# A change to a kernel

A Trainium2 kernel in Tile. Each change is traced through the code before it is run; then its result is given, and at the end why.

## The inputs

From the reference program:

~~~python
D_MODEL = 1024
BATCH = 1
SEQ = 512
DEPTH = 1
CTX_LEN = 256
GRID_W = 64
N_MOD = 6
ADA_SCALE = 0.5
LN_EPS = 1e-5
DN_ALPHA = (2 * DEPTH) ** 0.25
DN_BETA = (8 * DEPTH) ** -0.25
SSD_HEADS = 8
SSD_HEAD_DIM = 64
SSD_INNER = SSD_HEADS * SSD_HEAD_DIM
SSD_GROUPS = 2
SSD_STATE = 128
SSD_CONV = 3
SSD_CHUNK = 128
SSD_XBC = SSD_INNER + 2 * SSD_GROUPS * SSD_STATE
RWKV_HEADS = 4
RWKV_HEAD_DIM = 64
RWKV_WIDTH = RWKV_HEADS * RWKV_HEAD_DIM
RWKV_DECAY_LORA = 64
RWKV_ICLR_LORA = 64
RWKV_GATE_LORA = 128
RWKV_COLS = 3 * RWKV_WIDTH + 2 * RWKV_DECAY_LORA + 2 * RWKV_ICLR_LORA + RWKV_GATE_LORA
RWKV_LNX_EPS = 64e-5
GLA_HEADS = 4
GLA_KEY_DIM = 32
GLA_VAL_DIM = 64
GLA_K_WIDTH = GLA_HEADS * GLA_KEY_DIM
GLA_V_WIDTH = GLA_HEADS * GLA_VAL_DIM
GLA_GATE_LORA = 16
GLA_GATE_NORMALIZER = 16.0
GLA_CHUNK = 16
MIX_WIDTH = SSD_INNER + RWKV_WIDTH + GLA_V_WIDTH
N_EXPERTS = 64
TOP_K = 8
N_GROUPS = 8
TOPK_GROUPS = 4
EXPERT_DIM = 256
SHARED_DIM = 256
ROUTED_SCALE = 2.5
def setup_inputs(seed=0):
    out = dict(first_inputs(seed))
    for name, value in second_inputs(seed + 1).items():
        if name != "x":
            out[name + "_2"] = value
    return out
def setup_inputs(seed=0):
    import zlib
    import numpy as np
    out = dict(_drawn_inputs(seed))
    spreads = {}
    factors = {'ssd_conv_b': 3.512,
     'ssd_d': 3.195,
     'rwkv_w2': 3.695,
     'rwkv_a0': 6.4,
     'rwkv_kk': 2.67,
     'rwkv_lnx_w': 3.084,
     'rwkv_lnx_b': 4.662,
     'gla_norm_w': 2.88,
     'g_subln_2': 3.53,
     'g_ffn_2': 2.874,
     'g_final_2': 2.796}
    for name, (base, spread) in spreads.items():
        noise = np.random.default_rng([zlib.crc32(name.encode()), seed]).standard_normal(out[name].shape)
        drawn = base * np.exp(spread * noise) if base else spread * noise
        out[name] = jnp.asarray(drawn.astype(out[name].dtype))
    for name, factor in factors.items():
        out[name] = (out[name] * factor).astype(out[name].dtype)
    return out
~~~

## The kernel

This version passes the check below. Parts that the changes do not touch are left out, as marked.

~~~python
import math
from collections import deque
from contextlib import ExitStack
import numpy as np
import concourse.bacc as bacc
import concourse.bass as bass
import concourse.tile as tile
from concourse import mybir
from concourse._compat import with_exitstack
from concourse.bass_utils import run_bass_kernel_spmd
F32 = mybir.dt.float32
F32R = mybir.dt.float32r
# ... lines 13 to 16 left out
OP = mybir.AluOpType
AX = mybir.AxisListType
PSUM = bass.MemoryType.PSUM
DRAM = bass.MemoryType.DRAM
P = 128
D = 1024
KT = D // P
T = 512
TC = 256
TA = T + TC
NT = T // P
NTA = TA // P
NCH = TA // 64
LN_EPS = 1e-5
# ... lines 31 to 34 left out
def bc(ap, n):
    return ap.unsqueeze(len(ap.shape)).to_broadcast(list(ap.shape) + [n])
class Kernel:
# ... lines 38 to 44 left out
    def pool(self, name, bufs=1, space=None, ctx=None, side=None):
# ... lines 46 to 69 left out
    def ln_stats(self, pool, x, eps, tag):
        nc = self.nc
        st = pool.tile([P, 2, 6], F32, tag=tag + "st", name=tag + "st")
# ... lines 73 to 76 left out
        rs = pool.tile([P, 1], F32, tag=tag + "rs", name=tag + "rs")
        self.rstd(rs, mv[:, 1:2], 1.0, eps)
        return mv[:, 0:1], rs
    def consts(self):
# ... lines 81 to 88 left out
        self.identb = cp.tile([P, P], BF16, name="identb")
        nc.vector.tensor_copy(self.identb, self.ident)
        self.identr = cp.tile([P, P], F32R, name="identr")
# ... lines 92 to 124 left out
    def ada_chunk(self, n, wt, m, rows):
        nc = self.nc
        pm = (self.sm if rows == 2 else self.acc)(f"adap{n}")
# ... lines 128 to 132 left out
    def ada_first(self, loaded, chunks):
        nc = self.nc
        for n in chunks:
# ... lines 136 to 139 left out
            pv = pc[:, :8].rearrange("p (j r) -> p r j", r=2)
# ... lines 141 to 145 left out
    def ada_rest(self, chunks, w):
        nc = self.nc
        for n in chunks:
            m = self.ada_chunk(n, *self.ada_load(n, w), 1)
            which, half = n // 2, n % 2
# ... lines 151 to 153 left out
    def make_u(self, rest, prep, each):
        nc, I = self.nc, self.I
        V, G = nc.vector, nc.gpsimd
# ... lines 157 to 159 left out
        with ExitStack() as cx:
# ... lines 161 to 164 left out
            with ExitStack() as c2:
                aw = self.pool("adaw", bufs=2, ctx=c2)
                def load(*ts):
                    for t in ts:
                        src = I["ctx"][0, t * P:(t + 1) * P, :] if t < 2 else I["x"][0, (t - 2) * P:(t - 1) * P, :]
# ... lines 170 to 176 left out
                for t in (2, 3, 4, 5, 0, 1):
                    mu, rs = self.ln_stats(lp, lns[t], LN_EPS, "ln")
                    V.tensor_scalar(lns[t], lns[t], mu, rs, OP.subtract, OP.mult)
                def turn(k):
                    for (t0, n, r) in ((2, 4, 0), (0, 2, 1)):
                        pt = self.sm(f"ut{k}_{t0}")
                        for j in range(n):
                            nc.tensor.transpose(pt[:, j * P:(j + 1) * P], lns[t0 + j][:, k * P:(k + 1) * P], self.ident)
                        w = n * P
                        uf = lp.tile([P, 512], F32, tag="uf", name=f"uf{k}_{t0}", bufs=4)[:, :w]
                        sc, sh = self.sc1[:, r, k:k + 1], self.sh1[:, r, k:k + 1]
                        if n == 4:
                            V.tensor_scalar(uf, pt[:, :w], sc, sh, OP.mult, OP.add)
                        else:
                            nc.scalar.activation(uf, pt[:, :w], AF.Identity, bias=sh, scale=sc)
                        h, l = self.uh[:, k, t0 * P:t0 * P + w], self.ul[:, k, t0 * P:t0 * P + w]
                        nc.scalar.copy(h, uf)
                        (G if n == 2 else V).tensor_tensor(l, uf, h.bitcast(F32), OP.subtract)
                    each(k)
# ... lines 196 to 227 left out
    def toks(self, w, j, n, t, name, out=None):
        h, l = w
        pm = self.acc(name)[:, :n] if out is None else out
# ... lines 231 to 234 left out
    def project(self, cx, cs, rest):
# ... lines 236 to 285 left out
        nc.scalar.activation(self.gdr, self.gdr, AF.Tanh, scale=0.5)
# ... lines 287 to 293 left out
        with ExitStack() as cx:
            xp = self.pool("xp", bufs=2, ctx=cx)
            for g in range(4):
                w = self.wgran(5 + g, f"wx{g}")
                xsT = None
                for m in range(2):
                    j = g * 2 + m
                    if g < 2:
                        if m == 0:
                            xsT = xp.tile([P, 2, TA], F32, tag="xsT", name=f"xsT{g}", bufs=1)
                        dst = xsT[:, m]
                    else:
                        dst = self.bmT[:, m] if g == 2 else self.cmT[:, m]
# ... lines 307 to 342 left out
        nc.scalar.activation(dx, x, AF.Copy, scale=self.omx[:, j:j + 1])
# ... lines 344 to 365 left out
    def to_tok(self, dst, feats, n):
        nc = self.nc
        for t in range(0, n, 2):
            pt = self.sm("tt")
# ... lines 370 to 374 left out
    def ssd(self):
        nc = self.nc
        V, G = nc.vector, nc.gpsimd
        FWD, BWD = [0, 1, 2, 3, 4, 5], [1, 0, 5, 4, 3, 2]
        with ExitStack() as cx:
# ... lines 380 to 391 left out
            pv = pa[:, :96].rearrange("p (d t h) -> p d t h", d=2, t=NTA)
# ... lines 393 to 426 left out
            for t in range(2, NTA):
                xt = t - 2
                ts_, xs_ = slice(t * P, (t + 1) * P), slice(xt * P, (xt + 1) * P)
# ... lines 430 to 433 left out
                for d, tri in ((0, self.triu), (1, self.tril)):
# ... lines 435 to 440 left out
                    S = s2.tile([P, 8, P], F32, tag=f"sc{d}", name=f"sc{d}{t}")
                    for g in range(2):
                        pl = self.sm(f"seg{t}{d}{g}").rearrange("p (h l) -> p h l", l=P)
# ... lines 444 to 460 left out
                for d in range(2):
                    po = self.sm(f"yo{t}{d}")
# ... lines 463 to 471 left out
    def rms_groups(self, pool, dst, y, group, w, tag, gate=None):
# ... lines 473 to 478 left out
        ss = pool.tile([P, g], F32, tag=tag + "s", name=tag + "s")
# ... lines 480 to 487 left out
    def cums(self, pool, src, d, tag):
        nc = self.nc
        L = pool.tile([P, TA], F32, tag=tag + "L", name=tag + "L")
        E = pool.tile([P, TA], F32, tag=tag + "E", name=tag + "E")
        tot = pool.tile([P, NCH], F32, tag=tag + "T", name=tag + "T")
# ... lines 493 to 502 left out
    def gla(self):
        nc = self.nc
        V, G = nc.vector, nc.gpsimd
        FWD, BWD = [0, 1, 2, 3, 4, 5], [1, 0, 5, 4, 3, 2]
        with ExitStack() as cx:
# ... lines 508 to 519 left out
            for d, order in ((0, FWD), (1, BWD)):
# ... lines 521 to 531 left out
                L, E, tot = self.cums(gp, g, d, "gc")
# ... lines 533 to 558 left out
                for t in order:
                    pt = self.sm(f"gkt{d}{t}")[:, :P]
# ... lines 561 to 563 left out
                    st = g2.tile([P, 2, 256], F32, tag="gst", name=f"gsts{d}{t}")
                    for c in ((0, 1) if d == 0 else (1, 0)):
# ... lines 566 to 570 left out
                        if prev is None:
                            S = st[:, c]
                        else:
                            S = gp.tile([P, 256], F32, tag=f"gS{d}", name=f"gS{d}{t}{c}", bufs=11)
                            V.scalar_tensor_tensor(S, prev, dc[:, 2 * t + c:2 * t + c + 1], st[:, c], OP.mult, OP.add)
                        prev = S
            for t in range(2, NTA):
                xt = t - 2
                po = self.sm(f"go{t}")[:, :256].rearrange("p (h v) -> p h v", v=64)
                sc = []
                for d in range(2):
                    kc, qx, qq = qs[d]
                    for h in range(4):
                        hs = slice(h * 32, h * 32 + 32)
                        G.tensor_copy(qcs[d][hs, h], qx[hs, xt * P:(xt + 1) * P])
                    pl = self.sm(f"gsc{t}{d}").rearrange("p (h i) -> p h i", i=P)
                    nc.tensor.matmul(pl, kc[:, xt * P:(xt + 1) * P], qcs[d], start=True, stop=True)
                    S = g2.tile([P, 4, P], F32, tag=f"gs{d}", name=f"gss{t}{d}")
# ... lines 589 to 604 left out
    def rwkv(self):
        nc, I = self.nc, self.I
        V, G = nc.vector, nc.gpsimd
        ORDER = ([0, 1, 2, 3, 4, 5], [1, 0, 5, 4, 3, 2])
        pc = self.pcol
        with ExitStack() as cx:
            rp = self.rp = self.pool("rw", ctx=cx)
            w2 = self.w2 = rp.tile([P, 256], F32, name="w2")
# ... lines 613 to 620 left out
            V.tensor_scalar(self.omka, pc[:, PC["ka"]:PC["ka"] + 2], -1.0, 1.0, OP.mult, OP.add)
# ... lines 622 to 648 left out
            S = []
# ... lines 650 to 672 left out
    def rwkv_first(self, d, t, n):
        nc = self.nc
        V, G = nc.vector, nc.gpsimd
# ... lines 676 to 680 left out
        for X, O, sg_ in ((Q, QA, -1.0), (K, KA, 1.0)):
            for h in range(2):
                hs = slice(h * 64, h * 64 + 64)
# ... lines 684 to 702 left out
        V, G = nc.vector, nc.gpsimd
# ... lines 704 to 717 left out
    def rwkv_prep(self, d, t):
        nc = self.nc
        V, G = nc.vector, nc.gpsimd
# ... lines 721 to 723 left out
        ts_ = slice(t * P, (t + 1) * P)
        isx = t >= 2
        sh = [P, 2, P]
        tile_ = lambda tag, bufs=None: r2.tile(sh, F32, tag=f"{tag}{d}", name=f"{tag}{d}{t}", **({"bufs": bufs} if bufs else {}))
# ... lines 728 to 741 left out
        L, E = tile_("L", 1), tile_("E", 1)
# ... lines 743 to 751 left out
        nc.scalar.activation(dC, tot, AF.Exp, scale=-EC)
        ex = tile_("ex", 1)
        nc.scalar.activation(ex, L, AF.Exp, scale=EC)
        kd = tile_("kd", 1)
        for m in range(2):
            V.tensor_scalar(kd[:, m], a[:, m], pc[:, PC["ka"] + m:PC["ka"] + m + 1], self.omka[:, m:m + 1], OP.mult, OP.add)
# ... lines 758 to 771 left out
        nc.scalar.activation(E, E, AF.Exp, scale=-EC)
# ... lines 773 to 779 left out
    def rwkv_step(self, d, t, n, ready, S):
        nc = self.nc
        V, G = nc.vector, nc.gpsimd
# ... lines 783 to 796 left out
        pt = heads(ps("T0"))
# ... lines 798 to 830 left out
        hv = lambda ap: ap.rearrange("p m (h k) -> p (m h) k", h=2)
# ... lines 832 to 845 left out
        for h in range(2):
            hs = slice(h * 64, h * 64 + 64)
            for m in range(2):
                j = 2 * m + h
                for c in range(2):
                    cs = slice(c * 64, c * 64 + 64)
                    pm, pg = pmg[c][hs, 0, m], pmg[c][hs, 1, m]
# ... lines 853 to 859 left out
            py = ps("py")[:, :256].rearrange("p (m i) -> p m i", m=2)
# ... lines 861 to 878 left out
        for c in ((0, 1) if d == 0 else (1, 0)):
# ... lines 880 to 888 left out
            S = Sn
# ... lines 890 to 892 left out
    def rwkv_out(self, xt, y, ks, g2w, r2):
        nc = self.nc
        V, G = nc.vector, nc.gpsimd
# ... lines 896 to 908 left out
        st = r2.tile([P, 4, 6], F32, tag="gst", name=f"rst{xt}")
# ... lines 910 to 914 left out
        rs = r2.tile([P, 4], F32, tag="grs", name=f"rrs{xt}")
# ... lines 916 to 924 left out
    def transpose_split(self, h, l, srcs):
# ... lines 926 to 929 left out
        for k0 in range(0, KT, per):
            pt = self.sm("tsp")
# ... lines 932 to 934 left out
            pv = pt[:, :per * w].rearrange("p (k t) -> p k t", k=per)
            self.split(h[:, k0:k0 + per], l[:, k0:k0 + per], pv)
    def rowvec(self, pool, name, ap):
        t = pool.tile([P, ap.shape[-1]], F32, name=name)
        self.nc.sync.dma_start(t, ap.to_broadcast([P, ap.shape[-1]]))
        return t
    def normalize(self, pool, dst, src, tag):
        V = self.nc.vector
        mu, rs = self.ln_stats(pool, src, LN_EPS, tag)
        nb = pool.tile([P, 1], F32, tag=tag + "nb", name=tag + "nb")
        V.scalar_tensor_tensor(nb, mu, -1.0, rs, OP.mult, OP.mult)
        self.nc.scalar.activation(dst, src, AF.Identity, bias=nb, scale=rs)
# ... lines 947 to 951 left out
    def granule(self, kind, dt, n, name):
        q = self.free[kind]
        q.append(q.popleft())
        pool, tag = q[-1]
        return pool.tile([P, 2048], dt, tag=tag, name=name + kind, bufs=1)[:, :n]
    def load(self, src, name):
        raw = self.granule("r", F32, src.shape[-1], name)
        self.nc.sync.dma_start(raw, src)
# ... lines 960 to 965 left out
    def gran(self, src, name):
        return self.parts(self.load(src, name))
    def mix_out(self, cx, shared, begin):
        nc, I = self.nc, self.I
        V, G = nc.vector, nc.gpsimd
# ... lines 971 to 988 left out
        rw = r2.tile([P, D], F32, tag="hr", name="rw", bufs=1)[:, :512].rearrange("p (k n) -> p k n", k=KT)
# ... lines 990 to 992 left out
        self.hT = [None] * NT
        def out(t, *gs_):
            for g in gs_:
                gs = slice(g * 256, g * 256 + 256)
                pm = self.acc(f"wo{g}{t}")[:, :256]
                for k in range(KT):
                    c = slice(k * 256, k * 256 + 256)
                    self.mm3(pm, yT[t][0][:, k], yT[t][1][:, k], w[g][0][:, c], w[g][1][:, c], k == 0, k == KT - 1)
                tm = r2.tile([P, 256], F32, tag="mt", name=f"mt{g}{t}")
                V.tensor_tensor(tm, pm, g1b[:, gs], OP.mult)
                V.scalar_tensor_tensor(self.x[:, t, gs], self.x[:, t, gs], ALPHA, tm, OP.mult, OP.add)
        hs = [None] * NT
        def norm(t):
# ... lines 1006 to 1009 left out
            h = hs[t] = r2.tile([P, D], F32, tag="hr", name=f"h{t}", bufs=1)
# ... lines 1011 to 1014 left out
        def turn(t):
            self.hT[t] = [hp.tile([P, KT, P], F32R, tag=f"T{i}{t}", name=f"h{i}{t}") for i in range(2)]
            self.transpose_split(self.hT[t][0], self.hT[t][1], [hs[t]])
            self.route(t, r2, rb, rh, rl)
# ... lines 1019 to 1025 left out
        turn(0)
        norm(1)
        out(3, 1, 2, 3)
        turn(1)
        norm(2)
        shared(0)
        turn(2)
        norm(3)
        shared(1)
        turn(3)
# ... lines 1036 to 1038 left out
    def route(self, t, r2, rb, rh, rl):
        V = self.nc.vector
        E = 64
        pm = self.sm(f"rt{t}")[:, :E]
        for k in range(KT):
            self.mm3(pm, self.hT[t][0][:, k], self.hT[t][1][:, k], rh[:, k], rl[:, k], k == 0, k == KT - 1)
        s = r2.tile([P, E], F32, tag="s", name=f"s{t}")
        sel = r2.tile([P, E], F32, tag="sel", name=f"sel{t}")
        self.nc.scalar.activation(s, pm, AF.Sigmoid)
# ... lines 1048 to 1062 left out
        V.tensor_tensor(sel3, sel3, bc(gm[:, 0], 8), OP.mult)
        V.tensor_tensor(sel3, sel3, bc(gm[:, 1], 8), OP.add)
# ... lines 1065 to 1067 left out
        mask = self.mask[:, t]
        V.tensor_scalar(mask, sel, 1e30, None, OP.is_equal)
        pp = self.sm(f"pl{t}")[:, :E]
        for j in range(t):
            self.nc.tensor.matmul(pp, self.ones, self.mask[:, j], start=(j == 0), stop=False)
        self.nc.tensor.matmul(pp, self.triu, mask, start=(t == 0), stop=True)
        V.tensor_tensor(self.place[:, t], pp, mask, OP.mult)
        wts = r2.tile([P, E], F32, tag="wt", name=f"wts{t}")
        sm = r2.tile([P, 1], F32, tag="sm", name=f"sum{t}")
        V.tensor_tensor(wts, s, mask, OP.mult)
        V.tensor_reduce(sm, wts, AX.X, OP.add)
        V.reciprocal(sm, sm)
        V.tensor_scalar(wts, wts, sm, 2.5, OP.mult, OP.mult)
        for i in range(1, 4):
            part = self.tok[:, t, :, i]
            V.tensor_copy(part, wts)
            if i < 3:
                V.tensor_tensor(wts, wts, part, OP.subtract)
    def select(self, pool, dst, wt, places, toks, name):
# ... lines 1087 to 1095 left out
        nc.vector.tensor_copy(dst, ps[:, :1])
        nc.vector.tensor_reduce(wt, ps[:, 1:], AX.X, OP.add)
    def hidden(self, name, gr, ep, xh, xl):
        nc = self.nc
        pg = self.acc(name + "gu")
        for k in range(KT):
            c = slice(k % 4 * 512, k % 4 * 512 + 512)
            self.mm3(pg, xh[:, k], xl[:, k], gr[k // 4][0][:, c], gr[k // 4][1][:, c], k == 0, k == KT - 1)
        hid = ep.tile([P, 256], F32, tag="hid", name=name + "hid")
        nc.scalar.activation(hid, pg[:, :256], AF.Silu)
        nc.vector.tensor_tensor(hid, hid, pg[:, 256:], OP.mult)
        return hid
    def down(self, name, g2, ep, hid, put):
        nc = self.nc
        h2, l2 = [g.rearrange("p (k n) -> p k n", k=2) for g in g2]
        pt = self.sm(name + "ht")[:, :256].rearrange("p (k t) -> p k t", k=2)
        for k in range(2):
            nc.tensor.transpose(pt[:, k], hid[:, k * P:(k + 1) * P], self.ident)
        th = ep.tile([P, 2, P], F32R, tag="th", name=name + "th")
        tl = ep.tile([P, 2, P], F32R, tag="tl", name=name + "tl")
        self.split(th, tl, pt)
        for half in range(2):
            py = self.acc(name + f"y{half}")
            hs = slice(half * 512, half * 512 + 512)
            for k in range(2):
                self.mm3(py, th[:, k], tl[:, k], h2[:, k, hs], l2[:, k, hs], k == 0, k == 1)
            put(half, py)
# ... lines 1123 to 1129 stand in the diff
            sp = self.pool("slots", ctx=cx)
            self.mask, self.place = [sp.tile([P, NT, E], F32, name=n) for n in ("mask", "place")]
            self.tok = sp.tile([P, NT, E, 4], BF16, name="tok")
            self.tokb = sp.tile([P, NT], BF16, name="tokb")
            self.endr = sp.tile([1, P + 4], BF16, name="endr")
            V.tensor_copy(self.tokb, self.tokf)
            V.tensor_copy(self.endr, self.endf[:1])
            V.tensor_copy(self.tok[:, :, :, 0], self.iotap.unsqueeze(1).to_broadcast([P, NT, E]))
            self.ntot = sp.tile([1, 1], I32, name="ntot")
            self.oe, self.ob = [sp.tile([P, 32], F32, name=n) for n in ("oe", "ob")]
            oei = sp.tile([1, 32], I32, name="oei")
            with ExitStack() as c2:
                self.grans(self.pool("ew", ctx=c2), 2, 5)
                es = self.pool("es", bufs=2, ctx=c2)
                xg = [es.tile([P, D], F32, name="xg0", bufs=1)]
                G.memset(xg[0], 0.0)
                late = []
                def job(name, gr, x, put):
                    hid = self.hidden(name, gr, es, *x)
# ... lines 1149 to 1152 left out
                def find(j):
                    if j >= E + NJ:
                        return
                    idx[j] = [es.tile([P, 1], dt, tag=tag, name=f"{tag}{j}", bufs=5) for dt, tag in ((U32, "idx"), (F32, "wt"))]
                    if j < E:
                        self.select(es, *idx[j], lambda t: self.place[:, t, j:j + 1], lambda t: self.tok[:, t, j], f"sel{j}")
                    else:
                        self.select_job(self.ep, *idx[j], self.oe[:, j - E:j - E + 1], self.ob[:, j - E:j - E + 1], f"sel{j}")
# ... lines 1161 to 1164 left out
                def putter(name, end, scale=None):
                    yo = []
                    def put(half, py):
                        if half == 0:
                            yo.append(es.tile([P, D], F32, tag="yo", name="yo" + name))
                        o = yo[0][:, half * 512:half * 512 + 512]
                        if scale is None:
                            nc.scalar.copy(o, py)
                        else:
                            nc.scalar.activation(o, py, AF.Copy, scale=scale)
                        if half == 1:
                            end(yo[0])
                    return put
                src = lambda w: [w[:, i * 2048:(i + 1) * 2048] for i in range(3)]
                with ExitStack() as c3:
                    sh = []
                    def shared(t):
                        if t is None:
                            w = src(I["sh_pack"])
# ... lines 1184 to 1188 left out
                        job(f"sh{t}", sh, self.hT[t],
# ... lines 1190 to 1193 left out
                xg.append(ep.tile([P, D], F32, name="xg1", bufs=1))
                G.memset(xg[1], 0.0)
                for e in range(E + NJ):
                    if e == 8:
                        with ExitStack() as c3:
                            self.overflow_lists(self.pool("ol", ctx=c3), NJ)
# ... lines 1200 to 1203 left out
                    if e < E:
                        w = I["exp_pack"][e]
                    else:
                        er = nc.values_load(oei[:, e - E:e - E + 1], engines=(mybir.EngineType.SP,), min_val=0, max_val=63)
                        w = I["exp_pack"][bass.ds(er, 1)].rearrange("e p n -> p (e n)")
                    w = src(w)
# ... lines 1210 to 1222 left out
            self.overflow(sp, NJ)
    def select_job(self, pool, dst, wt, oe, ob, name):
        V = self.nc.vector
        E = 64
        one = pool.tile([P, E], F32, tag="one", name=name + "one")
        V.tensor_scalar(one, self.iota[:, :E], oe, None, OP.is_equal)
        pr = pool.tile([P, NT, 3, E], F32, tag="opr", name=name + "pr", bufs=1)
        pj = pool.tile([P, NT], F32, tag="opj", name=name + "pj")
        V.tensor_tensor(pr[:, :, 0], self.place, one.unsqueeze(1).to_broadcast([P, NT, E]), OP.mult)
        V.tensor_reduce(pj, pr[:, :, 0], AX.X, OP.add)
        V.scalar_tensor_tensor(pj, ob.to_broadcast([P, NT]), -float(P), pj, OP.mult, OP.add)
        pk = pool.tile([P, NT, 3], F32, tag="opk", name=name + "pk")
        for t in range(NT):
            V.tensor_tensor(pr[:, t], self.tok[:, t, :, 1:].rearrange("p e a -> p a e"), one.unsqueeze(1).to_broadcast([P, 3, E]), OP.mult)
        V.tensor_reduce(pk, pr, AX.X, OP.add)
# ... lines 1238 to 1240 left out
        self.select(pool, dst, wt, lambda t: pj[:, t:t + 1], lambda t: tk[:, t], name)
    def combine(self, done):
        nc, I = self.nc, self.I
        V, G = nc.vector, nc.gpsimd
        with ExitStack() as cx:
# ... lines 1246 to 1248 left out
            a = [m1.tile([P, D], F32, name=f"cy{t}") for t in range(NT)]
# ... lines 1250 to 1260 left out
    def overflow_lists(self, rp, nj):
        nc = self.nc
        V = nc.vector
        NO = 32
        pc = self.sm("cnt")[:, :64]
        for t in range(NT):
            nc.tensor.matmul(pc, self.ones, self.mask[:, t], start=(t == 0), stop=(t == NT - 1))
# ... lines 1268 to 1275 left out
        for i0 in range(0, NO, 8):
            le = rp.tile([P, 8, 64], F32, tag="le", name=f"le{i0}", bufs=1)
            V.tensor_tensor(le, cb.unsqueeze(1).to_broadcast([P, 8, 64]), bc(self.iota[:, i0:i0 + 8], 64), OP.is_le)
            V.tensor_reduce(self.oe[:, i0:i0 + 8], le, AX.X, OP.add)
            V.tensor_tensor(le, le, nb.unsqueeze(1).to_broadcast([P, 8, 64]), OP.mult)
            V.tensor_reduce(self.ob[:, i0:i0 + 8], le, AX.X, OP.add)
        V.tensor_tensor(self.ob, self.iota[:, :NO], self.ob, OP.subtract)
        V.tensor_scalar(self.ob, self.ob, 1.0, None, OP.add)
    def overflow(self, sp, j0):
        nc, I = self.nc, self.I
        V, G = nc.vector, nc.gpsimd
        ic = sp.tile([P, 1], F32, name="ic")
        V.memset(ic, float(j0))
        n = nc.values_load(self.ntot, min_val=0, max_val=31 - j0)
        with self.tc.For_i(0, n):
            with ExitStack() as cx:
# ... lines 1292 to 1294 left out
                V.tensor_scalar(one, self.iota[:, :32].unsqueeze(1).to_broadcast([P, 2, 32]), ic, None, OP.is_equal)
                ej = op.tile([P, 3], F32, name="oej")
                for i, src in enumerate((self.oe, self.ob)):
                    V.tensor_tensor(one[:, i], one[:, i], src, OP.mult)
                V.tensor_reduce(ej[:, :2], one, AX.X, OP.add)
# ... lines 1300 to 1309 left out
                x = op.tile([P, D], F32, name="oxg")
# ... lines 1311 to 1315 left out
                yo = op.tile([P, D], F32, name="oyo")
                def put(half, py):
                    nc.scalar.activation(yo[:, half * 512:half * 512 + 512], py, AF.Copy, scale=wt)
# ... lines 1319 to 1326 left out
    def norm_T(self, pool, gcol, name, jt, pt_):
        nc = self.nc
        V = nc.vector
        h = pool.tile([P, KT, T], F32R, tag="uh", name=name + "h")
        l = pool.tile([P, KT, T], F32R, tag="ul", name=name + "l")
        def tile_(t):
            ts_ = slice(t * P, (t + 1) * P)
            ss = self.n2.tile([P, 2], F32, tag="ss", name=f"{name}s{t}")
            for k in range(2):
                jk = self.pst(*jt, f"{name}j{t}{k}")
                nc.scalar.activation(jk, self.x[:, t, k * 512:(k + 1) * 512], AF.Square, accum_out=ss[:, k:k + 1])
            V.tensor_tensor(ss[:, :1], ss[:, :1], ss[:, 1:], OP.add)
            self.rstd(ss[:, :1], ss[:, :1], 1.0 / D, RMS_EPS)
            dg = self.n2.tile([P, P], F32, tag="dg", name=f"{name}d{t}")
            V.tensor_scalar(dg, self.ident, ss[:, :1], None, OP.mult)
            for k0 in range(0, KT, 4):
                pt = self.pst(*pt_, f"{name}p{t}{k0}").rearrange("p (k t) -> p k t", k=4)
                for k in range(4):
                    nc.tensor.matmul(pt[:, k], self.x[:, t, (k0 + k) * P:(k0 + k + 1) * P], dg, start=True, stop=True)
                for k in range(4):
                    g = gcol[:, k0 + k:k0 + k + 1]
                    hv, lv = h[:, k0 + k, ts_], l[:, k0 + k, ts_]
                    nc.scalar.activation(hv, pt[:, k], AF.Copy, scale=g)
                    V.scalar_tensor_tensor(lv, pt[:, k], g, hv.bitcast(F32), OP.mult, OP.subtract)
        return h, l, tile_
    def rope(self, dst, src, cs, sn, heads, half):
        V = self.nc.vector
        n = heads * 2 * half
        s4 = src.rearrange("p (h a d) -> p h a d", h=heads, a=2)
        d4 = dst.rearrange("p (h a d) -> p h a d", h=heads, a=2)
        t = self.w2.tile([P, 288], F32, tag="rtmp", name="rtmp")[:, :n].rearrange("p (h a d) -> p h a d", h=heads, a=2)
        sh = [P, heads, half]
        for a in range(2):
            V.tensor_tensor(t[:, :, a], s4[:, :, 1 - a], sn[:, a].unsqueeze(1).to_broadcast(sh), OP.mult)
            V.tensor_tensor(d4[:, :, a], s4[:, :, a], cs.unsqueeze(1).to_broadcast(sh), OP.mult)
        self.nc.gpsimd.tensor_tensor(dst, dst, t.rearrange("p h a d -> p (h a d)"), OP.add)
    def idx_weights(self, l):
        return [self.gran(self.I["w_in_pack"][l, :, k * 1184:(k + 1) * 1184], f"wi{l}x{k}") for k in range(2)]
    def block2(self, start):
        nc, I = self.nc, self.I
        with ExitStack() as cx:
# ... lines 1368 to 1373 left out
            norm = lambda l: self.norm_T(self.u, cols[:, l * 16:l * 16 + 8], f"nm{l}", ("po", 1), ("acc", 3))
# ... lines 1375 to 1377 left out
            for l in range(2):
                with ExitStack() as c2:
                    mh, ml = self.mixer2(l, c2, *nm[:2])
                with ExitStack() as c2:
                    up = self.pool(f"uf{l}", ctx=c2)
                    nf = self.norm_T(up, cols[:, l * 16 + 8:l * 16 + 16], f"nf{l}", ("lg", 2), ("pt", 2))
                    self.out2(l, mh, ml, nf[2])
                    self.dump(f"xm{l}", self.x)
                    if l == 0:
                        nm = norm(1)
                        self.ffn(l, c2, *nf[:2], nm[2])
                    else:
                        self.ffn(l, c2, *nf[:2], self.final(c2))
                self.dump(f"xf{l}", self.x)
    def pst(self, tag, bufs, name):
        return self.ps.tile([P, 512], F32, tag=tag, name=name, bufs=bufs)
    def mixer2(self, l, cx, uh, ul):
        nc, I = self.nc, self.I
        V, G = nc.vector, nc.gpsimd
# ... lines 1397 to 1408 stand in the diff
        sn = rp[:, 128:384].rearrange("p (t a d) -> p t a d", t=NT, a=2)
        csi = rp[:, 384:448].rearrange("p (t d) -> p t d", t=NT)
        sni = rp[:, 448:576].rearrange("p (t a d) -> p t a d", t=NT, a=2)
        lam_init = 0.8 - 0.6 * math.exp(-0.3 * l)
        lv = at.tile([P, 4, 64], F32, name="lv")
        for j, nm in enumerate(("lam_q1_2", "lam_k1_2", "lam_q2_2", "lam_k2_2")):
            nc.sync.dma_start(lv[:, j], I[nm][l:l + 1].to_broadcast([P, 64]))
        lm = at.tile([P, 2], F32, name="lm")
        V.tensor_tensor(lv[:, 0::2], lv[:, 0::2], lv[:, 1::2], OP.mult)
        V.tensor_reduce(lm, lv[:, 0::2], AX.X, OP.add)
        nc.scalar.activation(lm, lm, AF.Exp)
        nlam = at.tile([P, 1], F32, name="nlam")
        V.tensor_tensor(nlam, lm[:, 1:2], lm[:, 0:1], OP.subtract)
        V.tensor_scalar(nlam, nlam, lam_init, None, OP.subtract)
# ... lines 1423 to 1429 stand in the diff
                late.pop(0)()
        def indexer():
            w = self.wx if l == 0 else self.idx_weights(l)
            for t in range(NT):
                ts_ = slice(t * P, (t + 1) * P)
                pm = self.acc(f"pi{t}")[:, :296]
                for k in range(KT):
                    c = slice(k % 4 * 296, k % 4 * 296 + 296)
                    self.mm3(pm, uh[:, k, ts_], ul[:, k, ts_], w[k // 4][0][:, c], w[k // 4][1][:, c], k == 0, k == KT - 1)
# ... lines 1439 to 1445 stand in the diff
                G.tensor_copy(st[:, :8, 2], st[:, :8, 0])
                G.tensor_copy(st[:, 8, 1], st[:, 8, 0])
                V.tensor_tensor(st[:, 8, 2], r3[:, 8], st[:, 8, 0].bitcast(F32), OP.subtract)
                def turn(t=t, st=st, ts_=ts_):
                    for j0, n in ((0, 4), (4, 4), (8, 1)):
                        pt = self.pst("pt", 2, "iT").bitcast(F32R)[:96, :n * P].rearrange("p (m q) -> p m q", m=n)
                        for m in range(n):
                            nc.tensor.transpose(pt[:, m], st[:, j0 + m].rearrange("p a d -> p (a d)"), self.identr)
                        if n == 4:
                            nc.scalar.copy(iqT[:, j0:j0 + 4, ts_], pt)
                        else:
# ... lines 1457 to 1466 stand in the diff
                for k in range(KT):
# ... lines 1468 to 1483 stand in the diff
        sc = [None] * NT
        def score(b):
            n = (b + 1) * P
            bs = slice(b * P, (b + 1) * P)
            sc[b] = s = at.tile([P, T], F32, tag="sc", bufs=3, name=f"sc{b}")[:, :n]
            for j in range(8):
                pd = self.pst("lg", 2, f"ix{b}{j}")[:, :n]
                nc.tensor.matmul(pd, iqT[:, j, bs], ikT[:, :n], start=True, stop=True)
                if j == 0:
                    V.tensor_scalar(s, pd, 0.0, iw[:, b, j:j + 1], OP.max, OP.mult)
                else:
                    r = w2.tile([P, T], F32, tag="lg", name=f"rl{b}{j}", bufs=4)[:, :n]
                    nc.scalar.activation(r, pd, AF.Relu)
                    V.scalar_tensor_tensor(s, r, iw[:, b, j:j + 1], s, OP.mult, OP.add)
            V.memset(s[:64, n - 64:], NEG)
            self.dump(f"isc{l}{b}", s)
        def rounds(b, r0, r1):
            s = sc[b]
            for r_ in range(r0, r1):
                m8 = w2.tile([P, 8], F32, tag="m8", name=f"m8{b}{r_}")
                V.max(m8, s)
                V.match_replace(s, m8, s, PICKED)
# ... lines 1506 to 1520 stand in the diff
            V.tensor_scalar(mxv, mxv, -0.125, None, OP.mult)
            return pl, lg, mxv
        def pv(out, p, v, c0, w, b):
            n = b + 1
            pt = self.pst("pt", 2, "pT")[:, :n * P].rearrange("p (s q) -> p s q", s=n)
            for s in range(n):
                nc.tensor.transpose(pt[:, s], p[:, s * P:(s + 1) * P], self.ident)
            st = w2.tile([P, NT, P], F32, tag="pTs", name="pTs")[:, :n]
# ... lines 1529 to 1607 stand in the diff
        for g, t in [(g, t) for g in (0, 1) for t in range(NT)] + [(g, t) for t in range(NT) for g in (2, 3)]:
            gs_ = slice(g * 256, g * 256 + 256)
            ts_ = slice(t * P, (t + 1) * P)
            if t == 0:
                w[g] = self.gran(self.I["w_out_pack"][l, :, g * 2048:(g + 1) * 2048], f"wo{l}{g}")
            pm = self.acc(f"wo{t}")[:, :256]
            for k in range(KT):
                c = slice(k * 256, k * 256 + 256)
                self.mm3(pm, mh[:, k, ts_], ml[:, k, ts_], w[g][0][:, c], w[g][1][:, c], k == 0, k == KT - 1)
            self.nc.vector.tensor_tensor(self.x[:, t, gs_], self.x[:, t, gs_], pm, OP.add)
            if g == 3:
                done(t)
    def ffn(self, l, cx, uh, ul, done):
        nc, I = self.nc, self.I
        V = nc.vector
        hp = self.pool(f"hid{l}", ctx=cx)
        h2 = self.pool(f"hid2{l}", bufs=2, ctx=cx)
        NF = 11
        for grp in range(2):
            f0 = grp * NF
            hh = hp.tile([P, NF, T], F32R, tag="hh", name=f"hh{grp}")
            hl = hp.tile([P, NF, T], F32R, tag="hl", name=f"hl{grp}")
            for f in range(0, NF, 2):
                nf = min(2, NF - f)
                sl = slice((f0 + f) * 1024, (f0 + f + nf) * 1024)
                wg = self.gran(I["w_gate_pack"][l, :, sl], f"wg{l}{grp}{f}")
                wu = self.gran(I["w_up_pack"][l, :, sl], f"wu{l}{grp}{f}")
                for j in range(nf):
                    ps = []
                    for nm, (wh, wl) in (("g", wg), ("u", wu)):
                        pm = self.acc(f"ff{nm}")
                        for hs in (slice(0, 256), slice(256, 512)) if grp + f == 0 else (slice(0, T),):
                            for k in range(KT):
                                c = slice((j * 8 + k) * P, (j * 8 + k + 1) * P)
                                self.mm3(pm[:, hs], wh[:, c], wl[:, c], uh[:, k, hs], ul[:, k, hs], k == 0, k == KT - 1)
                        ps.append(pm)
# ... lines 1644 to 1647 left out
            for half in range(2):
                hs_ = slice(half * 512, half * 512 + 512)
                pd = [self.pst(tag, bufs, f"dn{t}") for t, (tag, bufs) in enumerate((("lg", 2), ("lg", 2), ("pt", 2), ("pt", 2)))]
                def down(t, f, n, w):
                    ts_ = slice(t * P, (t + 1) * P)
                    for j in range(n):
                        c = slice(j * 512, j * 512 + 512)
                        self.mm3(pd[t], hh[:, f + j, ts_], hl[:, f + j, ts_], w[0][:, c], w[1][:, c], f + j == 0, f + j == NF - 1)
                o = (half * 22 + f0) * 512
                w = [(f, n, self.gran(I["w_down_pack"][l, :, o + f * 512:o + (f + n) * 512], f"wd{l}{grp}{half}{f}"))
# ... lines 1658 to 1660 left out
                for t in range(NT):
# ... lines 1662 to 1664 left out
                    if grp + half == 2:
                        done(t)
    def rms_rows(self, pool, dst, src, g, tag):
        nc = self.nc
        ss = pool.tile([P, 1], F32, tag=tag + "ss", name=tag + "ss")
        nc.scalar.activation(dst, src, AF.Square, accum_out=ss)
        self.rstd(ss, ss, 1.0 / D, RMS_EPS)
        nc.vector.scalar_tensor_tensor(dst, src, ss, g, OP.mult, OP.mult)
    def final(self, cx):
# ... lines 1674 to 1677 left out
        def tile_(t):
            y = p2.tile([P, D], F32, tag="y", name=f"fy{t}")
# ... lines 1680 to 1682 left out
    def mixer(self, c1):
        rest = self.mixer_consts(c1)
        self.mx = self.pool("mx", ctx=c1)
        with ExitStack() as cs:
            with ExitStack() as cx:
                self.up = self.pool("u", ctx=cx)
                self.project(cx, cs, rest)
            with ExitStack() as cx:
                aw = self.pool("adaw2", ctx=cx)
                self.mods = self.dram.tile([4, D], F32, name="mods")
# ... lines 1693 to 1713 left out
PCOLS = [("c", 8), ("c_ctx", 8), ("conv_w", 24), ("conv_b", 8), ("mu", 36), ("w0", 4), ("a0", 4), ("kk", 2),
         ("ka", 2), ("rk", 2), ("gb", 2)]
# ... lines 1716 to 1725 left out
CONSTS = [("ident", P), ("ones", P), ("mhalf", 32), ("lowrow", P), ("negrow", 64), ("triu", P), ("iota", P), ("iota1", P), ("iotap", 1),
# ... lines 1727 to 1730 left out
def const_arrays():
# ... lines 1732 to 1735 left out
    v = {"ident": r == q, "ones": full(1.0, P), "mhalf": full(-0.5, 32), "lowrow": full(q < 64, P), "negrow": full(NEG, 64),
# ... lines 1737 to 1753 left out
def pack(inputs):
    g = {k: np.asarray(inputs[k]) for k in inputs}
    cols = {"c": col(g["c"]), "c_ctx": col(g["c_ctx"]), "conv_w": col(g["ssd_conv_w"][0]), "conv_b": col(g["ssd_conv_b"][0]),
            "mu": col(g["rwkv_mu"][0]), "w0": col(g["rwkv_w0"][0]), "a0": col(g["rwkv_a0"][0]), "kk": col(g["rwkv_kk"][0]),
            "ka": col(g["rwkv_ka"][0]), "rk": col(g["rwkv_rk"][0]), "gb": col(g["gla_gb"][0])}
# ... lines 1759 to 1763 left out
def pack_experts(w1, w3, w2):
# ... lines 1765 to 1767 left out
    b = w2.reshape(e, 2, P, D).transpose(0, 2, 1, 3).reshape(e, P, 2048)
# ... lines 1769 to 1805 left out
    a.update(levels=level_array(), rope=rope_array())
    return a
def kernel(**inputs):
# ... lines 1809 to 1811 left out
    for name, a in layout(d).items():
        arrays[f"in_{name}_dram"] = a
        I[name] = nc.dram_tensor(f"in_{name}_dram", a.shape, mybir.dt.from_np(a.dtype), kind="ExternalInput").ap()
# ... lines 1815 to 1819 left out
~~~

## The check

Each version is built for the chip and then run in the instruction-level simulator with its race detector on. The run must end, and the outputs must be finite and agree with the reference within bounds. A version can fail by a data race, a semaphore race, a deadlock, NaN or inf, wrong values, a read of memory that it has not written, or a refusal by the build. The simulator fills memory that was never written with NaN and refuses most reads of bytes that still belong to an earlier tile. Tile gives a tile its slot at its first write; tiles of one tag take their slots in the order in which the code first writes them, while other ready work may be reordered; a deadlock over slots is found when the kernel is built. The race detector takes semaphore waits and drains, with what follows from them, as order. Queue order serves between TensorE's matmuls and transposes, except in the row-tile case below; on another engine it does not order a compute instruction's write after an earlier compute instruction's read, whatever the distance. It also counts as data races, when nothing orders them, two engines on one PSUM bank and 32-partition quadrant, reads included; two matmuls from different row tiles of one tiling mode into one bank and quadrant; and two Pool instructions in which different Q7 cores both read or both write the same 16 partitions, the cores being counted from each operand's start partition. A wait on an engine's compute instruction covers its earlier compute instructions. Most reads of SBUF or PSUM bytes last written under another tensor's name are refused, padding included.

## Change 1, to the kernel above

~~~diff
--- before.py
+++ after.py
@@ -1123,7 +1123,7 @@
     def moe(self):
         nc, I = self.nc, self.I
         V, G = nc.vector, nc.gpsimd
-        E, NJ = 64, 3
+        E, NJ = 64, 1
         self.hrows = self.dram.tile([T, D], F32, name="hrows")
         self.yrows = self.dram.tile([T, D], F32, name="yrows")
         with ExitStack() as cx:
@@ -1397,12 +1397,11 @@
         at = self.pool(f"at{l}", ctx=cx)
         self.w2 = self.pool(f"w2{l}", bufs=2, ctx=cx)
         w2 = self.w2
-        qA, kA = [at.tile([P, 4, T], F32, name=n) for n in ("qA", "kA")]
-        vA, vB = [at.tile([P, NT, 512], F32, name=n) for n in ("vA", "vB")]
-        iqT = at.tile([96, 8, T], F32R, tag="iq", name="iqT")
+        new_set = lambda name: at.tile([P, 10, T], F32R, tag="set", bufs=2, name=name)
+        iqT = new_set("iqT")[:96, :8]
         ikT = at.tile([96, T], F32R, name="ikT")
         iw = at.tile([P, NT, 8], F32, name="iw")
-        mixA = at.tile([P, NT, 512], F32, name="mixA")
+        mix = at.tile([P, NT, D], F32, name="mix")
         rp = at.tile([P, 576], F32, name="rope")
         nc.sync.dma_start(rp, I["rope"])
         cs = rp[:, 0:128].rearrange("p (t d) -> p t d", t=NT)
@@ -1423,7 +1422,6 @@
         gs = at.tile([P, P], F32, name="gs")
         nc.sync.dma_start(gs, I["g_subln_2"][l:l + 1].to_broadcast([P, P]))
         V.tensor_scalar(gs, gs, 1.0 - lam_init, None, OP.mult)
-        SEG = {"qa": qA, "ka": kA, "va": vA, "vb": vB}
         late = []
         def catch_up():
             while late:
@@ -1439,7 +1437,7 @@
                 r = w2.tile([P, 288], F32, tag="ri", name=f"ri{t}")
                 self.rope(r, pm[:, :288], csi[:, t], sni[:, t], 9, 16)
                 nc.scalar.activation(iw[:, t], pm[:, 288:296], AF.Copy, scale=1 / 16.0)
-                st = w2.tile([P, 9, 3, 32], F32R, tag="rs", name=f"rs{t}", bufs=1)
+                st = w2.tile([P, 864], F32R, tag="st", name=f"rs{t}").rearrange("p (h a d) -> p h a d", h=9, a=3)
                 r3 = r.rearrange("p (h d) -> p h d", h=9)
                 nc.scalar.copy(st[:, :, 0], r3)
                 V.tensor_tensor(st[:, :8, 1], r3[:, :8], st[:, :8, 0].bitcast(F32), OP.subtract)
@@ -1457,10 +1455,15 @@
                             nc.scalar.copy(ikT[:, ts_], pt[:, 0])
                 catch_up()
                 late.append(turn)
+        sets, vals = {}, {}
         def project(what, half):
             o = 2368 + ("qa", "ka", "va", "qb", "kb", "vb").index(what) * 4096 + half * 2048
             wh, wl = self.gran(I["w_in_pack"][l, :, o:o + 2048], f"wi{l}{what}{half}")
-            dst = SEG[what]
+            key = what[1] + str(half)
+            if what[0] == "q":
+                sets[key] = new_set("set" + key)
+            elif what[0] == "v":
+                vals[key] = at.tile([P, NT, 256], F32, tag="v", bufs=2, name="v" + key)
             for t in range(NT):
                 ts_ = slice(t * P, (t + 1) * P)
                 pm = self.acc(f"pj{what}{t}")[:, :256]
@@ -1468,16 +1471,29 @@
                     c = slice(k * 256, k * 256 + 256)
                     self.mm3(pm, uh[:, k, ts_], ul[:, k, ts_], wh[:, c], wl[:, c], k == 0, k == KT - 1)
                 if what[0] == "v":
-                    nc.scalar.copy(dst[:, t, half * 256:half * 256 + 256], pm)
+                    nc.scalar.copy(vals[key][:, t], pm)
                     catch_up()
                     continue
                 r = w2.tile([P, 256], F32, tag="rq", name=f"rq{what}{t}")
                 self.rope(r, pm, cs[:, t], sn[:, t], 4, 32)
-                def turn(r=r, ts_=ts_):
-                    pt = self.pst("pt", 2, "hT")[:, :256].rearrange("p (m q) -> p m q", m=2)
-                    for m in range(2):
-                        nc.tensor.transpose(pt[:, m], r[:, m * P:(m + 1) * P], self.ident)
-                    nc.scalar.copy(dst[:, half * 2:half * 2 + 2, ts_], pt)
+                st = w2.tile([P, 864], F32R, tag="st", name=f"st{what}{t}")[:, :768].rearrange("p (j d) -> p j d", j=6)
+                if what[0] == "q":
+                    r3 = r.rearrange("p (j d) -> p j d", j=4)
+                    nc.scalar.copy(st[:, :4, :64], r3)
+                    G.tensor_copy(st[:, :4, 64:], st[:, :4, :64])
+                    V.tensor_tensor(st[:, 4:].rearrange("p a (e d) -> p (a e) d", e=2), r3, st[:, :4, :64].bitcast(F32), OP.subtract)
+                else:
+                    r4 = r.rearrange("p (a e d) -> p a e d", a=2, e=2)
+                    s4 = st[:, :4].rearrange("p (a e) (u d) -> p a (e u) d", a=2, u=2)
+                    hv = s4[:, :, 0::3]
+                    nc.scalar.copy(hv, r4)
+                    V.tensor_tensor(s4[:, :, 1:3], r4, hv.bitcast(F32), OP.subtract)
+                def turn(st=st, ts_=ts_):
+                    for j0, n, o in ((0, 4, 0), (4, 2, 8)) if what[0] == "q" else ((0, 4, 4),):
+                        pt = self.pst("pt", 2, "hT").bitcast(F32R)[:, :n * P].rearrange("p (m q) -> p m q", m=n)
+                        for m in range(n):
+                            nc.tensor.transpose(pt[:, m], st[:, j0 + m], self.identr)
+                        nc.scalar.copy(sets[key][:, o:o + n, ts_], pt)
                 catch_up()
                 late.append(turn)
         Mb = [None] * NT
@@ -1506,15 +1522,20 @@
             if r1 == 16:
                 Mb[b] = at.tile([P, T], BF16, tag="Mb", bufs=3, name=f"Mb{b}")[:, :s.shape[-1]]
                 V.tensor_scalar(Mb[b], s, PICKED, NEG, OP.not_equal, OP.mult)
-        def logits(q, k, b, j, name, mask=None):
+        def logits(kind, i, b, j, mask=None):
+            name = f"l{kind}{b}{i}{j}"
             n = (b + 1) * P
-            hs = slice(j % 2 * 64, j % 2 * 64 + 64)
-            pl = self.pst("lg", 2, name)[:, :n]
-            nc.tensor.matmul(pl, q[hs, j // 2, b * P:n], k[hs, j // 2, :n], start=True, stop=False)
+            nn = max(n, 256)
+            S = sets[f"{kind}{i}"]
+            bs, hs = slice(b * P, n), slice(j % 2 * 64, j % 2 * 64 + 64)
+            pl = self.pst("lg", 2, name)
+            nc.tensor.matmul(pl[:, :nn], S[:, j, bs], S[:, 4 + j, :nn], start=True, stop=False)
+            nc.tensor.matmul(pl[:, :nn], S[hs, 8 + j // 2, bs], S[hs, 4 + j, :nn], start=False, stop=False)
             if mask is None:
-                nc.tensor.matmul(pl[:, n - 64:], self.lowrow[:1], self.negrow[:1], start=False, stop=True)
+                nc.tensor.matmul(pl[:, n - 64:n], self.lowrow[:1], self.negrow[:1], start=False, stop=True)
             else:
-                nc.tensor.matmul(pl, self.identb, mask, start=False, stop=True)
+                nc.tensor.matmul(pl[:, :n], self.identb, mask, start=False, stop=True)
+            pl = pl[:, :n]
             lg = w2.tile([P, T], F32, tag="lg", name=name + "e", bufs=4)[:, :n]
             mxv = w2.tile([P, 1], F32, tag="mxv", name=name + "m", bufs=4)
             V.tensor_reduce(mxv, pl, AX.X, OP.max)
@@ -1529,79 +1550,73 @@
             nc.scalar.copy(st, pt)
             for s in range(n):
                 nc.tensor.matmul(out, st[:, s], v[:, s, c0:c0 + w], start=(s == 0), stop=(s == n - 1))
-        def attend(b):
-            po = self.pst("po", 1, f"oA{b}").rearrange("p (h d) -> p h d", h=8)
-            rA = w2.tile([P, 8], F32, tag="rA", name=f"rA{b}")
-            for h in range(8):
-                pl, lg, mxv = logits(qA, kA, b, h, f"lA{b}{h}", Mb[b])
-                nc.scalar.activation(lg, pl, AF.Exp, bias=mxv, scale=0.125, accum_out=rA[:, h:h + 1])
-                pv(po[:, h], lg, vA, h * 64, 64, b)
+        po = self.pst("po", 1, f"po{l}").rearrange("p (a n) -> p a n", a=2)
+        unit = [0]
+        def out():
+            unit[0] += 1
+            return po[:, unit[0] % 2]
+        def attend(b, i):
+            o = out().rearrange("p (h d) -> p h d", h=4)
+            rA = w2.tile([P, 4], F32, tag="rA", name=f"rA{b}{i}")
+            for j in range(4):
+                pl, lg, mxv = logits("a", i, b, j, Mb[b])
+                nc.scalar.activation(lg, pl, AF.Exp, bias=mxv, scale=0.125, accum_out=rA[:, j:j + 1])
+                pv(o[:, j], lg, vals[f"a{i}"], j * 64, 64, b)
             V.reciprocal(rA, rA)
-            V.tensor_tensor(mixA[:, b].rearrange("p (h d) -> p h d", h=8), po, bc(rA, 64), OP.mult)
-        def differ(b, mh, ml):
-            bs = slice(b * P, (b + 1) * P)
-            po = self.pst("po", 1, f"oB{b}").rearrange("p (h d) -> p h d", h=4)
-            for h in range(4):
+            V.tensor_tensor(mix[:, b, i * 256:i * 256 + 256].rearrange("p (h d) -> p h d", h=4), o, bc(rA, 64), OP.mult)
+        def differ(b, i):
+            o = out().rearrange("p (h d) -> p h d", h=2)
+            for h in range(2):
                 ps_ = []
-                rB = w2.tile([P, 2], F32, tag="rB", name=f"rB{b}{h}")
+                rB = w2.tile([P, 2], F32, tag="rB", name=f"rB{b}{i}{h}")
                 for c in range(2):
-                    pl, lg, mxv = logits(qB, kB, b, 2 * h + c, f"lB{b}{h}{c}")
+                    pl, lg, mxv = logits("b", i, b, 2 * h + c)
                     nc.scalar.activation(lg, pl, AF.Exp, bias=mxv, scale=0.125, accum_out=rB[:, c:c + 1])
                     ps_.append(lg)
                 V.reciprocal(rB, rB)
                 V.tensor_tensor(rB[:, 1:2], rB[:, 1:2], nlam, OP.mult)
                 V.tensor_scalar(ps_[1], ps_[1], rB[:, 1:2], None, OP.mult)
                 V.scalar_tensor_tensor(ps_[0], ps_[0], rB[:, 0:1], ps_[1], OP.mult, OP.add)
-                pv(po[:, h], ps_[0], vB, h * P, P, b)
-            ob = w2.tile([P, 512], F32, tag="ob", name=f"ob{b}", bufs=1)
-            ss = w2.tile([P, 4], F32, tag="obs", name=f"obs{b}")
-            nc.scalar.activation(ob, po.rearrange("p h d -> p (h d)"), AF.Square)
-            ob3 = ob.rearrange("p (h d) -> p h d", h=4)
-            V.tensor_reduce(ss, ob3, AX.X, OP.add)
+                pv(o[:, h], ps_[0], vals[f"b{i}"], h * P, P, b)
+            ss = w2.tile([P, 2], F32, tag="obs", name=f"obs{b}{i}")
+            m = mix[:, b, 512 + i * 256:512 + i * 256 + 256].rearrange("p (h d) -> p h d", h=2)
+            nc.scalar.activation(m, o, AF.Square)
+            V.tensor_reduce(ss, m, AX.X, OP.add)
             self.rstd(ss, ss, 1.0 / P, RMS_EPS)
-            V.tensor_tensor(ob3, po, bc(ss, P), OP.mult)
-            G.tensor_tensor(ob3, ob3, gs.unsqueeze(1).to_broadcast([P, 4, P]), OP.mult)
-            for k0, src in ((0, mixA[:, b]), (4, ob)):
+            V.tensor_tensor(m, o, bc(ss, P), OP.mult)
+            G.tensor_tensor(m, m, gs.unsqueeze(1).to_broadcast([P, 2, P]), OP.mult)
+        def finish(b, mh, ml):
+            bs = slice(b * P, (b + 1) * P)
+            for k0 in (4, 0):
                 pt = self.pst("pt", 2, "mT").rearrange("p (k t) -> p k t", k=4)
                 for k in range(4):
-                    nc.tensor.transpose(pt[:, k], src[:, k * P:(k + 1) * P], self.ident)
+                    nc.tensor.transpose(pt[:, k], mix[:, b, (k0 + k) * P:(k0 + k + 1) * P], self.ident)
                 self.split(mh[:, k0:k0 + 4, bs], ml[:, k0:k0 + 4, bs], pt)
         indexer()
-        project("qa", 0)
+        catch_up()
         for b in range(1, NT):
             score(b)
-        project("qa", 1)
+        project("qb", 0)
         rounds(1, 0, 8)
-        project("ka", 0)
+        project("kb", 0)
         rounds(1, 8, 16)
-        project("ka", 1)
-        rounds(2, 0, 6)
-        project("va", 0)
-        rounds(2, 6, 12)
-        project("va", 1)
-        rounds(2, 12, 16)
-        qkB = at.tile([P, 2, 4, T], F32, tag="iq", name="qkB")
-        qB, kB = qkB[:, 0], qkB[:, 1]
-        SEG.update(qb=qB, kb=kB)
-        attend(0)
-        project("qb", 0)
-        attend(1)
-        project("qb", 1)
-        rounds(3, 0, 4)
-        project("kb", 0)
-        rounds(3, 4, 8)
-        attend(2)
-        project("kb", 1)
-        rounds(3, 8, 12)
         project("vb", 0)
-        rounds(3, 12, 16)
-        project("vb", 1)
+        for steps in (
+                (("qb", 1), (differ, 0, 0), (differ, 1, 0), (2, 0, 6), ("kb", 1), (differ, 2, 0), (differ, 3, 0), (2, 6, 12), ("vb", 1)),
+                (("qa", 0), (differ, 0, 1), (differ, 1, 1), (2, 12, 16), ("ka", 0), (differ, 2, 1), (differ, 3, 1), (3, 0, 6), ("va", 0)),
+                (("qa", 1), (attend, 0, 0), (attend, 1, 0), (3, 6, 12), ("ka", 1), (attend, 2, 0), (3, 12, 16), (attend, 3, 0), ("va", 1))):
+            for f, *a in steps:
+                if isinstance(f, str):
+                    project(f, *a)
+                elif isinstance(f, int):
+                    rounds(f, *a)
+                else:
+                    f(*a)
         mh = self.u.tile([P, KT, T], F32R, tag="uh", name=f"mh{l}")
         ml = self.u.tile([P, KT, T], F32R, tag="ul", name=f"ml{l}")
         for b in range(NT):
-            differ(b, mh, ml)
-            if b == 0:
-                attend(3)
+            attend(b, 1)
+            finish(b, mh, ml)
         return mh, ml
     def out2(self, l, mh, ml, done):
         w = [None] * 4
~~~

### Trace

1. The diff in order.
   - `moe`: `NJ` 3 → 1, so fewer static overflow jobs and more of the `For_i` in `overflow`.
   - `mixer2` buffers: `qA`, `kA`, `vA`, `vB`, `iqT`/`qkB` (tag "iq") and `mixA` go. Added are tag "set" (two of [P,10,T] F32R) and `mix` [P,NT,D].
   - `SEG` is removed.
   - Indexer staging moves to tag "st", [P,864], two slots.
   - `project`: per-half sets, per-half values (tag "v", two slots), F32R high/low staging and a new `turn`.
   - `logits`: two F32R matmuls plus the mask, width `nn`, in PSUM tag "lg".
   - `attend`/`differ` work by half, using one PSUM tile `po{l}` in halves; `finish` is new.
   - A new schedule replaces the old one.

2. `NJ = 1`. The static loop runs e = 0..64. `find` stops at j >= 65, and e = 64 reads `oei[:, 0:1]`. `overflow(sp, NJ)` starts `ic` at 1.0 and loads `ntot` with `max_val=31 - j0` = 30. `overflow_lists(..., NJ)` receives the same number. Could jobs 1 and 2 be lost? The loop selects `iota == ic` against `oe` and `ob`, which hold 32 entries, so they move into the dynamic loop. The lines that write `ntot`, and parts of the body, are left out. The printed ones take the count as a parameter throughout.

3. Space. Before: qA, kA 16384; vA, vB 16384; iq 16384; mixA 8192; rs 3456; ob 2048. That is 62848 bytes. After: set 2 × 20480 = 40960; v 2 × 4096 = 8192; mix 16384; st 2 × 3456 = 6912. That is 72448 bytes. Growth is 9600 bytes. The granule pools, constants and the `u` pool are partly left out, so no total can be formed. This stays a residual risk.

4. Layout of a set. For q, st[:, 0:4] holds head j as (high, high): `nc.scalar.copy(st[:, :4, :64], r3)` then `G.tensor_copy(st[:, :4, 64:], st[:, :4, :64])`. st[:, 4:6] viewed as "(a e) d" holds the low part of head 2a+e at columns e*64. The turns put these at set indices 0..3 and 8..9, so after transposition q_low of head j sits at index 8+j//2, partitions (j%2)*64. That matches `S[hs, 8 + j // 2, bs]`.

5. For k, `s4` has four 64-blocks per a: (e0u0, e0u1, e1u0, e1u1). `s4[:, :, 0::3]` takes blocks 0 and 3, two elements along that axis, agreeing with `r4`'s e = 2. Blocks 1 and 2 get the low parts, e0 then e1. So an even head is (high, low) and an odd head is (low, high). Does the second matmul meet k_high? For j = 1, hs = 64..127 and u1 of e1 is high. For j = 0, hs = 0..63 is high. The K = 128 product gives q_high·(k_high + k_low) whichever the order, and the second adds q_low·k_high. Only low·low is dropped. The index map closes.

6. Width. For b = 0, n = 128 and nn = 256, so keys 128..255 are read. Are they written? `differ(0, 0)` follows `project("vb", 0)`, whose first `catch_up()` runs the last kb turn, so all 512 columns exist. The same holds for b1 (vb1 before `differ(0,1)`), a0 (va0 before `attend(0,0)`) and a1 (va1 before `attend(0,1)`). `pl[:, 128:256]` is never read, since `pl = pl[:, :n]` precedes the reduce. For b = 3, n = nn = 512, one bank exactly.

7. Accumulation and row tiles. The flags are start on the first K = 128 matmul, then start=False on K = 64, then the mask with stop. For odd j the K = 64 matmul uses rows 64..127. Do two row tiles of one mode meet in one bank? The group holds K = 128, K = 64 and K = 1 (or K = 128 with `identb`), with only one K = 64 member. When the "lg" slot is reused, the ScalarE and VectorE readers of the old tile stand between. Both operands of the K = 64 product start at the same partition. The Trainium skill page on TensorE asks that the tile position match the operands' start partitions, and it does. The mask columns `n - 64:n` are the old ones.

8. Staging slots "st". In `project` at t, st_t is written, then `catch_up()` runs the turn for st_{t-1}, then turn t is queued. Two live tiles, two slots. At t+1 the new tile needs the slot of st_{t-1}, whose transposes are already traced. The indexer obeys the same pattern, and `catch_up()` after `indexer()` drains t = 3 before `score(1)`. The late closures take `st` and `ts_` as defaults; `key` and `what` are local to each `project` call, so they do not shift.

9. "set" slots. Order: iqT, b0, b1, a0, a1. b1 is first written in the catch-up of `project("qb", 1)`, after all three `score` calls, iqT's last readers. a0 takes b0's slot; `differ(3, 0)`, b0's last reader, stands before `("qa", 0)`. a1 takes b1's slot, and `differ(3, 1)` stands before `("qa", 1)`. No reader of an old set is traced after the new one's first write, so no wait cycle. Bytes: the q turns fill 0..3 and 8..9, the k turns 4..7, over all 128 partitions; reads are of those only. iqT uses 96 partitions and is read over 96.

10. "v" slots. Order: b0, b1, a0, a1. va0 follows `differ(3, 0)` and va1 follows `differ(3, 1)`. `pv` reads `v[:, s, c0:c0 + w]`: for A, j*64 up to 256; for B, h*128 up to 256. Both are inside the tile.

11. The shared `po`. Halves 0 and 1 lie in one bank. While `differ` unit u is squared by ScalarE, TensorE may want to write unit u+1's half: a collision by the Trainium skill's PSUM page, if nothing orders it. Both halves belong to one tensor, for which Tile serialises any two engines on one bank. start=True on the next group clears bits of the whole bank but leaves data. Groups run to completion one after another in `pv`, so no partial sum is open when another group starts. The previous norm's junk tile on tag "po" is complete before, and `out2` uses "lg" for its norm.

12. Rounds and masks. Row block 1 gets 0..8, 8..16; block 2 gets 0..6, 6..12, 12..16; block 3 gets 0..6, 6..12, 12..16. `rounds(f, *a)` with f = 2 gives `rounds(2, 0, 6)`. `Mb[1]` and `Mb[2]` exist before `attend(1,0)` and `attend(2,0)`; `(3, 12, 16)` stands directly before `attend(3, 0)`. Block 0 keeps `Mb[0]` None and takes the lowrow mask. Three "Mb" slots hold three tiles.

13. Outputs. `mix` columns i*256 hold A and 512 + i*256 hold B; `finish` sends columns (k0+k)*128 to mh index k0+k, equal to the old order. `differ` writes m by ScalarE, reduces, rewrites it by VectorE from `o` (one PSUM input), and GpSimd multiplies SBUF only. `mh` and `ml` are first written after the last `project`, so `uh` and `ul` are finished.

14. Operand types. F32R operands come from `scalar.copy`, a VectorE subtract or a GpSimd copy into F32R tiles, as matmul and transpose inputs. The staging access patterns have at most three free dims.

15. Weighing. No certain fault was met. The riskiest new access is the two-half `po` bank, closed by the same-tensor bank ordering; next is set reuse, closed by `(differ, 3, 0)` before `("qa", 0)`. What remains open is the 9600-byte growth and the dynamic overflow loop's unseen lines. The forecast is a pass.

Verdict before the run: it passes the check (chance of passing: 77 in 100).

### Result

The version passed the check.

## Why change 1 passed

A near version read memory that it had not written, or went out of bounds:

~~~text
RuntimeError: Attempt to read data for sbuf tensor iqT_14912 (id: 2145) accessed memory that's potentially conflicting with
  - e64g0l_14339 (line 956, id: 2058)
~~~

From that version to this one:

~~~diff
--- before.py
+++ after.py
@@ -1594,4 +1594,5 @@
                 self.split(mh[:, k0:k0 + 4, bs], ml[:, k0:k0 + 4, bs], pt)
         indexer()
+        catch_up()
         for b in range(1, NT):
             score(b)
~~~

The near version broke in the indexer's deferred work. In `indexer()` each `turn` transposes the staging tile and fills 128 columns of `iqT` and `ikT`. It goes into `late` and is run by the next `catch_up()`. After t = 3 one turn is still queued, the one for columns 384..511.

`score(3)` reads those columns: `iqT[:, j, bs]` with b = 3 is exactly them, and `ikT[:, :n]` with n = 512 includes them. In the old schedule `project("qa", 0)` stood between `indexer()` and the scores, and its first `catch_up()` ran the last turn. The change moves projection after the scores, and the bare `catch_up()` takes over that duty.

The near version lacks only that line. Its last turn would run inside `project("qb", 0)`, after `score(3)` was traced, so no earlier write of those columns exists for Tile to order the read after. The message says a read for `iqT_14912` touched bytes conflicting with `e64g0l_14339`, whose name fits a granule of expert job 64. The message gives no columns; the reader is likely the `score(3)` matmul.

The rule comes from the check and the message: most reads of SBUF or PSUM bytes are refused unless the bytes were last written under the tensor's own name.

The later sets are safe for a like reason. Each set's last k turn runs in the first `catch_up()` of the `v` projection, which precedes every `logits` on that set.

The trace in hindsight. The forecast was right. Step 8 decided the case: it states that `catch_up()` after `indexer()` drains t = 3 before `score(1)`. It did not add that `score(3)` is the call that needs those columns. Step 15 ranked the `po` bank and set reuse as riskiest, while the near version broke at the drain. Step 6 closed the same kind of risk for the sets.

The result settles step 3's open doubt: the 9600 bytes of growth fit. It also settles for the simulator that `NJ = 1` gives right values on the test's inputs, where step 2 rested on left-out lines; whether jobs beyond the first occur there is not printed. Steps 7 and 11 are borne out in the simulator, with nothing shown for the chip.

To carry over. When a schedule change removes or moves a call that also flushed a queue of deferred writes, find the last queued closure and check that something runs it before the first read of the columns it fills.
